# A change to a kernel

A Trainium2 kernel in raw Bass. Each change is traced through the code before it is run; then its result is given, and at the end why.

## The inputs

From the reference program:

~~~python
D_MODEL = 1024
BATCH = 1
SEQ = 512
DEPTH = 2
HEAD_DIM = 64
N_Q_HEADS = 8
N_KV_HEADS = 2
GQA_GROUP = N_Q_HEADS // N_KV_HEADS
ATTN_WIDTH = N_Q_HEADS * HEAD_DIM
KV_WIDTH = N_KV_HEADS * HEAD_DIM
N_CONV_GROUPS = 8
CONV_WIDTH = N_CONV_GROUPS * HEAD_DIM
MIX_WIDTH = ATTN_WIDTH + CONV_WIDTH
CONV_K = 3
WINDOW = 128
BLOCK = 128
D_FF = 2816
NORM_EPS = 1e-6
Q_END = ATTN_WIDTH
K_END = Q_END + KV_WIDTH
V_END = K_END + KV_WIDTH
CB_END = V_END + CONV_WIDTH
CC_END = CB_END + CONV_WIDTH
CH_END = CC_END + CONV_WIDTH
IN_WIDTH = CH_END
DEPTH_2 = 1
CONV_CH = D_MODEL // 2
CONV_WIDTH_2 = 31
MLA_HEADS = 8
QK_NOPE = D_MODEL // 16
QK_ROPE = D_MODEL // 32
V_DIM = D_MODEL // 16
Q_LORA = 3 * D_MODEL // 8
KV_LORA = D_MODEL // 4
N_BRANCH = 2
IN_COLS = 2 * CONV_CH + Q_LORA + KV_LORA + QK_ROPE + N_BRANCH * D_MODEL
MEM_LEN = 256
X_HEADS = 4
X_HEAD_DIM = D_MODEL // 8
D_FF_2 = 4 * D_MODEL
Q_BLOCK = 128
ROPE_THETA = 10000.0
EPS = 1e-6
_drawn_inputs = setup_inputs
def setup_inputs(seed=0):
    out = dict(first_inputs(seed))
    for name, value in second_inputs(seed + 1).items():
        if name != "x":
            out[name + "_2"] = value
    return out
def setup_inputs(seed=0):
    import zlib
    import numpy as np
    out = dict(_drawn_inputs(seed))
    spreads = {}
    factors = {'attn_sink': 4.452,
     'norm_mix_g_2': 6.8,
     'conv_b_2': 4.358,
     'conv_ln_g_2': 7.323,
     'conv_ln_b_2': 8.0,
     'q_norm_g_2': 8.0,
     'kv_norm_g_2': 8.0,
     'norm_xattn_g_2': 8.0,
     'norm_mem_g_2': 8.0,
     'norm_mlp_g_2': 10.12,
     'final_norm_g_2': 8.003}
    for name, (base, spread) in spreads.items():
        noise = np.random.default_rng([zlib.crc32(name.encode()), seed]).standard_normal(out[name].shape)
        drawn = base * np.exp(spread * noise) if base else spread * noise
        out[name] = __import__('jax').numpy.asarray(drawn.astype(out[name].dtype))
    for name, factor in factors.items():
        out[name] = (out[name] * factor).astype(out[name].dtype)
    return out
~~~

## The kernel

This version passes the check below. Parts that the changes do not touch are left out, as marked.

~~~python
from collections import namedtuple
from contextlib import ExitStack
import concourse.bass as bass
from concourse import mybir
P = 128
ALU = mybir.AluOpType
ACT = mybir.ActivationFunctionType
AX = mybir.AxisListType
F32 = mybir.dt.float32
F32R = mybir.dt.float32r
ds = bass.ds
RING = 4
AHEAD = 3
UNIT = 8 * P
LANDED = 64
MASKED = 1e30
def build(nc, t, out):
    S, D = t["x"].shape[1:]
    L, _, FF = t["ffn1_wg"].shape
    KC = D // P
    TB = S // P
    FC = FF // P
    EPS = 1e-6
# ... lines 24 to 27 left out
    CC = CW // P
# ... lines 29 to 37 left out
    QC, KVC = QL // P, KVL // P
# ... lines 39 to 45 left out
    FP = FF2 // P // 2
# ... lines 47 to 54 left out
    QT = S // 2
# ... lines 56 to 63 left out
        for grp, (f0, f1) in enumerate(groups[1:]):
# ... lines 65 to 79 left out
    MGROUPS = [(0, 6), (6, 12), (12, 18), (18, 24), (24, 2 * FP)]
    MFAST = (2 * FP - MPLAIN) // 2
# ... lines 82 to 86 left out
    with ctx:
        def sem(name):
            return ctx.enter_context(nc.semaphore(name))
        LINE, ROW = 64, 512
        base = (nc.sbuf_base + LINE - 1) // LINE * LINE
        at = [base]
# ... lines 93 to 100 left out
        ones = sb("ones", P)
# ... lines 102 to 104 left out
        fin = sb("fin", 2 * TB)
        aligned(4 * S)
        x = sb("x", KC * S)
        X_AT = at[0]
# ... lines 109 to 111 left out
        whi = sb("whi", RING * UNIT, F32R)
        wlo = sb("wlo", RING * UNIT, F32R)
        P2_AT = at[0]
        inv = sb("inv", S)
        acc = sb("acc", S)
# ... lines 117 to 122 left out
        gains = sb("gains", 13 * KC)
# ... lines 124 to 143 left out
        tmp = [sb(f"tmp{i}", S) for i in range(4)]
# ... lines 145 to 167 left out
        at[0] = region
# ... lines 169 to 171 left out
        at[0] = region
# ... lines 173 to 185 left out
        assert at[0] <= top, (at[0] - top)
        at[0] = region
        gate_a = sb("gate_a", KC * S)
        latf = sb("latf", (QC + KVC) * S, off=at[0])
        a2h = sb("a2h", CC * S, F32R)
        a2l = sb("a2l", CC * S, F32R)
        sq7 = sb("sq7", KC * S, off=at[0])
# ... lines 193 to 196 left out
        gate_d = sb("gate_d", (QC + KVC) * S, off=at[0])
        lath = sb("lath", (QC + KVC) * S, F32R)
        chi = sb("chi", CC * S, F32R, off=at[0])
        latl = sb("latl", (QC + KVC) * S, F32R)
        zpad = sb("zpad", CC * ZW)
        clo = sb("clo", CC * S, F32R, off=at[0])
        zc = sb("zc", CC * S)
        lsq = sb("lsq", (QC + KVC) * S, off=at[0])
# ... lines 205 to 208 left out
        assert at[0] <= nc.sbuf_usable_end, (at[0], nc.sbuf_usable_end)
        gate = [gate_a[:, i * S:(i + 1) * S] for i in range(KC)] + [gate_b8[:, :]] \
            + [zpad[:, i * ZW + PADZ:(i + 1) * ZW] for i in (0, 2)] + [gate_d[:, i * S:(i + 1) * S] for i in range(5)]
        at[0] = x.manual_sbuf_range[0]
        v2st = sb("v2st", 2 * TB * S, F32R)
        v2_half = lambda i, e: v2st[:, 2 * i * S:2 * (i + 1) * S].rearrange("p (h n) -> p h n", n=P)[:, :, e * HD:(e + 1) * HD]
        mgh, mgl = xhi, xlo
        at[0] = X_AT
# ... lines 217 to 219 left out
        at[0] = region
        xbh = sb("xbh", KC * S, F32R)
        xbl = sb("xbl", KC * S, F32R)
        memr = sb("memr", MB * D)
        mscr = sb("mscr", MB * D, off=at[0])
# ... lines 225 to 232 left out
        assert at[0] <= nc.sbuf_usable_end, (at[0], nc.sbuf_usable_end)
        at[0] = region
        a3h = sb("a3h", H3 * S, F32R)
        a3l = sb("a3l", H3 * S, F32R)
        at[0] = region
        at[0] = top
        xg = sb("xg", KC * S, off=X_AT)
        at[0] = region + 2 * FP * S * 4
        assert at[0] + 2 * KC * S * 2 <= nc.sbuf_usable_end, at[0]
        yout = sb("yout", 2 * TB * 512, off=at[0])
        bank = [ctx.enter_context(nc.psum_tensor(f"bank{i}", [P, 512], F32)) for i in range(3)]
        psS = ctx.enter_context(nc.psum_tensor("psS", [P, 1024], F32))
        psT = ctx.enter_context(nc.psum_tensor("psT", [P, 1024], F32))
        psO = ctx.enter_context(nc.psum_tensor("psO", [P, 512], F32))
        gate_b = [bank[0], psS[:, 0:512]]
        up_b = [bank[1], bank[2]]
# ... lines 249 to 255 stand in the diff
        v3_b = [bank[0], bank[1]]
        tap_b = bank[2][:, :]
# ... lines 258 to 264 stand in the diff
        s_hi = sem("weights_hi_ready")
        s_split = sem("weights_split")
        s_used = sem("weights_used")
        s_first = sem("first_params_landed")
        s_par2 = sem("params2_landed")
        s_rows = sem("param_rows_turned")
        s_gn = sem("params_in_columns")
# ... lines 272 to 276 left out
        s_x = sem("x_ready")
# ... lines 278 to 281 left out
        s_ss = sem("sum_of_squares")
        s_var = sem("variance_ready")
        s_rt = sem("root_ready")
# ... lines 285 to 390 left out
        d_oh = sem("cross_out_hi_ready")
        d_ol = sem("cross_out_lo_ready")
        m_r = sem("mlp_relu_done")
        m_sq = sem("mlp_squared")
        m_hi = sem("mlp_hi_ready")
        m_lo = sem("mlp_lo_ready")
        s_o = sem("out_scaled")
# ... lines 398 to 403 stand in the diff
        k_xh = sem("x_quarter_sums_hi_ready")
        k_xl = sem("x_quarter_sums_lo_ready")
        k_t = sem("weight_sums_made")
        k_h = sem("corner_weights_hi_ready")
        k_lo = sem("fast_weights_lo_ready")
        k_pe = sem("fast_product_done")
        k_sn = sem("fast_partial_copied")
# ... lines 411 to 431 left out
        C_XO = C_X3 + len(ORDER3)
        C_MLP = C_XO + KC // 2
        WINDOWS_AT = MPLAIN + 1
        MLAST_AT = WINDOWS_AT + 4 * MFAST
        assert (C_MLP + WINDOWS_AT) % RING == 0
        FIRST_G, FIRST_ADD = sum(net.fast for net in NETS), 2 * L * ADDS
        FINAL1, LATQ, LATKV, FIRSTN, LNVAR, XATTN, MLPN, FINAL2 = range(3 * L, 3 * L + 8)
        SUM7, SUMQ, SUMKV, SUMLN = range(FINAL1 + 1, FINAL1 + 5)
        G67, GX, GM, G6, GF, GMEM, G7 = range(3 * L, 3 * L + 7)
# ... lines 441 to 458 left out
        early = [bank[0][:, :], bank[1][:, :], down_b[0], down_b[1], bank[2][:, :],
                 bank[0][:, :], bank[1][:, :], down_b[0], down_b[1], bank[0][:, :]]
        bank_of = dict(zip(FRONT, early))
        bank_of[("hq", 0)], bank_of[("hk", 0)] = bank[1][:, :], down_b[1]
        bank_of[("a", 2)], bank_of[("g", 2)] = bank[0][:, :], down_b[0]
# ... lines 464 to 469 left out
        def hidden(tile):
            s = tile % MHT
            if s < HT:
                return chunk(hhi, s), chunk(hlo, s)
            return ((hid12h[:, :], hid12l[:, :]), (hid13h[:, :], hid13l[:, :]))[s - HT]
        mlp_tiles = lambda grp: MGROUPS[grp][1] - MGROUPS[grp][0]
# ... lines 476 to 478 left out
        def slot(c):
            return c % RING
        def wcols(buf, c, k, n=P):
            a = slot(c) * UNIT + k * P
            return buf[:, a:a + n]
        def chunk(buf, c, lo=0, n=S):
            return buf[:, c * S + lo:c * S + lo + n]
# ... lines 486 to 492 stand in the diff
            cs = slice(i * (D // 2), (i + 1) * (D // 2))
            eng.dma_start(xin[:, :].rearrange("p (i d) -> p i d", i=TB)[:, :, cs],
                          t["x"].rearrange("o (i p) d -> p (o i) d", p=P)[:, :, cs]).then_inc(s_xin[i], 16)
        def unit_of(kind, i):
            return C_IN + ORDER.index((kind, i))
        def cross_unit(kind, i):
# ... lines 499 to 509 left out
        def _(sp):
            def slot_free(c, q):
                sp.wait_ge(s_split, q + (c + 1))
            def dst(c, k0, k1):
                a = slot(c) * UNIT
                return raw[:, a + k0 * P:a + k1 * P].rearrange("p (k n) -> p k n", n=P)
# ... lines 516 to 518 left out
            def cols(w, l, k0, k1, j0):
                v = w[ds(l, 1), k0 * P:k1 * P, ds(j0, P)]
                return v.rearrange("o (k p) n -> p (o k) n", p=P)
            def ffn(c0, q0, l, nf, wg, wu, wd):
                net = NETS[nf]
                PLAIN, FAST, GROUPS, SIDES, LAST_AT = net.plain, net.fast, net.groups, net.sides, net.last_at
                def down_rows(u, grp, m):
                    load(c0 + u, q0, cols(wd, l, GROUPS[grp][0], GROUPS[grp][1], m * P))
                def side_rows(w, i):
# ... lines 528 to 532 left out
                    for grp, m in chunks:
                        ks = [k for g_, m_, k in unit if m_ == m]
                        k0 = GROUPS[grp][0] + ks[0]
                        sp.dma_start(dst(c, at_k, at_k + len(ks)), cols(wd, l, k0, k0 + len(ks), m * P)
# ... lines 537 to 597 left out
            first = {"a": A0, "g": GT0, "q": CQ0, "kv": CKV0, "gate": GL0}
            vw = t["w_ukv_2"][0].rearrange("(k p) (h t n) -> p k h t n", p=P, t=2, n=HD)
            for j, (kind, i) in enumerate(ORDER):
                c = C_IN + j
                if kind in first:
                    load(c, 0, c2(w, 0, KC, first[kind] + i * P))
                    if (kind, i) == ("kv", 1):
                        sp.wait_ge(s_x, (FINAL1 + 1) * KC)
# ... lines 606 to 661 left out
            def mlp_side_rows(w, i):
# ... lines 663 to 666 left out
                for j, (grp, m) in enumerate(chunks):
                    ks = [k for g_, m_, k in MSIDES[w, i] if (g_, m_) == (grp, m)]
                    k0 = MGROUPS[grp][0] + ks[0]
# ... lines 670 to 684 left out
            for i in range(TB):
                for hf in range(2):
                    sp.wait_ge(s_oc[hf], i + 1)
                sp.dma_start(ov[:, i, :], yout[:, i * D:(i + 1) * D]).then_inc(s_out[i % 2], 16)
            for i in range(2):
                sp.wait_ge(s_out[i], 16 * TB // 2)
        @block.tensor
        def _(pe):
            def unit(c, q, dest, tiles, rhs_hi, rhs_lo, start=True, stop=True, ready=None):
                pe.wait_ge(s_split, q + (c + 1 + RING))
# ... lines 695 to 767 left out
            def ffn(c0, q0, N, nf, sum_at):
# ... lines 769 to 856 left out
                def last_down(m, k0, k1):
                    n, f0 = tiles_in(-1), GROUPS[-1][0]
# ... lines 859 to 879 left out
            def scores(l, s):
                blk, g = s // 2, s % 2
                n = P if blk == 0 else 2 * P
                k0 = max(blk - 1, 0) * P
# ... lines 884 to 1010 left out
            def project(h, part):
                c = unit_of("head", h)
                dest, k0, n, l0 = (bank_of[("hq", h)], 0, QC, 0) if part == "q" else (bank_of[("hk", h)], QC, KVC, QC)
# ... lines 1014 to 1218 left out
            def cross_v(j):
                c = cross_unit("v", j)
                pe.wait_ge(s_split, c + 1 + RING)
# ... lines 1222 to 1255 left out
            def cross_out(m, heads):
                c, i = C_XO + m // 2, m % 2
                pe.wait_ge(s_split, c + 1 + RING)
# ... lines 1259 to 1269 left out
            pe.wait_ge(s_sq, (FINAL1 + 2) * KC)
            pe.matmul(psO[:, :], ones[:, :], acc[:, :], start=True, stop=True).then_inc(s_ss, 1)
            cross_q(0, lambda k: pe.wait_ge(s_xl, (FINAL1 + 1) * KC + k + 1))
# ... lines 1273 to 1314 left out
            def mlp_sum():
                pe.wait_ge(s_sq, (FINAL1 + 3) * KC)
                pe.matmul(psO[:, :], ones[:, :], acc[:, :], start=True, stop=True).then_inc(s_ss, 1)
# ... lines 1318 to 1329 left out
            def mlp_side(w, i):
                for j, (grp, m, k) in enumerate(MSIDES[w, i]):
# ... lines 1332 to 1336 left out
                    if m == 0:
                        pe.wait_ge(m_lo, MGROUPS[grp][0] + k + 1)
                    a, dest = (2 * i + 1) * UNIT + j * P, side_b[r % 3]
                    hh, hl = hidden(MGROUPS[grp][0] + k)
                    pe.matmul(dest, whi[:, a:a + P], hh, start=k == 0, stop=False)
                    pe.matmul(dest, whi[:, a:a + P], hl, start=False, stop=False)
                    mm = pe.matmul(dest, wlo[:, a:a + P], hh, start=False, stop=k == mlp_tiles(grp) - 1)
                return mm
            def mlp_window(w):
                c, g = C_MLP + WINDOWS_AT + 4 * w, FIRST_G + w
                bank_a, bank_c, bank_d = bank[0][:, :], bank[1][:, :], psT[:, 0:S]
# ... lines 1348 to 1360 left out
                mlp_terms(bank_a, whi, wlo, 0, mlp_summed(1), False, True).then_inc(k_pe, 1)
# ... lines 1362 to 1365 left out
                mlp_terms(bank_c, whi, wlo, S, mlp_summed(0), True, True).then_inc(s_used, 1)
                pe.wait_ge(k_lo, 4 * g + 4)
                pe.wait_ge(k_sn, SN_AT(w) + 2)
                mlp_terms(bank_a, whi, wlo, 2 * UNIT, mlp_summed(2), False, True).then_inc(k_pe, 1)
# ... lines 1370 to 1372 left out
                mlp_terms(bank_a, whi, wlo, 2 * UNIT + S, mlp_corner(4, QT), False, True).then_inc(s_used, 1)
                pe.wait_ge(s_split, c + 3 + RING)
                pe.wait_ge(k_ev, EV_AT(w) + 3)
                mlp_terms(bank_c, dwh, dwl, 0, mlp_summed(3), False, True).then_inc(k_pe, 1)
                pe.wait_ge(s_split, c + 4 + RING)
                mlp_side(w, 1).then_inc(s_used, 1)
            def mlp_last(m, k0, k1):
                c, (f0, f1) = C_MLP + MLAST_AT + m, MGROUPS[-1]
                for k in range(k0, k1):
                    hh, hl = hidden(f0 + k)
                    pe.matmul(down_b[m % 2], wcols(whi, c, k), hh, start=k == 0, stop=False)
                    pe.matmul(down_b[m % 2], wcols(whi, c, k), hl, start=False, stop=False)
                    mm = pe.matmul(down_b[m % 2], wcols(wlo, c, k), hh, start=False, stop=k == f1 - f0 - 1)
                if k1 == f1 - f0:
                    mm.then_inc(s_used, 1)
            for f in range(MPLAIN):
                if f == 0:
                    two_units_by_terms(C_MLP, mlp_b, FINAL1 + 2, mlp_sum)
                elif f >= 2:
                    if f >= 4:
                        pe.wait_ge(m_r, f - 3)
                    unit(C_MLP + f, 0, mlp_b[f % 4], KC, *xk())
            pe.wait_ge(s_split, C_MLP + MPLAIN + 1 + RING)
            mlp_side(-1, 1).then_inc(s_used, 1)
            for w in range(MFAST):
                mlp_window(w)
            n = mlp_tiles(-1)
            pe.wait_ge(k_ev, EV_AT(MFAST) - 6)
            pe.wait_ge(k_xa, FIRST_ADD + (len(MGROUPS) - 1) * KC - 2)
            for k0, k1 in ((0, n - 1), (n - 1, n)):
                pe.wait_ge(m_lo, MGROUPS[-1][0] + k1)
# ... lines 1404 to 1433 stand in the diff
            def split(c, q, tiles=8):
                act.wait_ge(landed[slot(c)], q * (LANDED // RING) + LANDED * (c // RING + 1))
                if q + c >= RING:
                    act.wait_ge(s_used, q + (c - RING + 1))
                if HEAD_TILES.get(q + c) == QC + KVC:
                    act.wait_ge(s_kw, 16 * (sorted(HEAD_TILES).index(c) // 2 + 1))
                a, n = slot(c) * UNIT, HEAD_TILES.get(q + c, tiles) * P
                act.activation(whi[:, a:a + n], raw[:, a:a + n], ACT.Copy).then_inc(s_hi, 1)
            def root(N, dest=inv, v=var):
                act.wait_ge(s_var, N + 1)
                act.activation(dest[:, :], v[:, :], ACT.Abs_reciprocal_sqrt).then_inc(s_rt, 1)
            def squares_hi(N):
                act.wait_ge(s_sq, N * KC + KC)
                act.activation(acch[:, :], acc[:, :], ACT.Copy).then_inc(s_nh, 1)
            def x_hi(N, m, dest=xhi):
                act.wait_ge(s_x, N * KC + m + 1)
                act.activation(dest[:, ds(m * S, S)], x[:, ds(m * S, S)], ACT.Copy,
                               scale=gains[:, ds(N * KC + m, 1)]).then_inc(s_xh, 1)
            def ffn(c0, q0, N, nf):
# ... lines 1453 to 1465 left out
                def sums_hi(j, i):
                    c, g = c0 + 4 * (PLAIN + j), G0 + j
                    if i:
                        act.wait_ge(s_split, q0 + c + 1 + RING)
# ... lines 1470 to 1495 left out
                def gained(i):
                    act.wait_ge(k_xs, 16 * nf + 4 * i)
                    for h in range(2):
                        m = i + 4 * h
                        e = act.activation(xg2[:, h * S:(h + 1) * S], chunk(x, m), ACT.Copy, scale=gains[:, ds(N * KC + m, 1)])
                    e.then_inc(k_xg, 1)
                def quarters_hi(i):
                    act.wait_ge(k_xs, 16 * nf + 4 * i + 4)
                    act.activation(xsh[:, i * 4 * QT:(i + 1) * 4 * QT], xsum[:, :], ACT.Copy).then_inc(k_xh, 1)
# ... lines 1505 to 1530 left out
                def fast_window(w):
# ... lines 1532 to 1538 left out
                    act.activation(part[0][:, 0:QT], bank[0][:, 0:QT], ACT.Copy).then_inc(k_sn, 1)
# ... lines 1540 to 1547 left out
                    act.activation(part_f[0][:, :], bank[0][:, 0:QT], ACT.Copy).then_inc(k_sn, 1)
# ... lines 1549 to 1551 left out
                    act.activation(part[1][:, 0:QT], bank[0][:, 0:QT], ACT.Copy).then_inc(k_sn, 1)
# ... lines 1553 to 1571 left out
                for m in range(KC):
                    ahead(LAST_AT + m + AHEAD)
                    x_hi(N + 1, m)
                    if m == 0:
                        act.activation(acc[:, :], chunk(x, m), ACT.Square).then_inc(s_sq, 1)
# ... lines 1577 to 1580 left out
            def mix(l, q, N):
# ... lines 1582 to 1591 left out
                for i in range(5):
# ... lines 1593 to 1595 left out
                    if i == 2:
                        act.wait_ge(s_vt, l + 1)
                        act.activation(vhi[:, :], psT[:, 0:S], ACT.Copy).then_inc(s_vh, 1)
# ... lines 1599 to 1611 left out
                for u in range(3 * CC + 1):
                    if 0 <= u - 3 < STEPS1:
# ... lines 1614 to 1617 left out
                        act.activation(yhi[rows, 0:4 * S].rearrange("p (c n) -> p c n", c=4)[:, :, blk * P:(blk + 1) * P],
                                       psO[rows, :].rearrange("p (c n) -> p c n", c=4), ACT.Copy).then_inc(a_oh, 1)
                    if 0 <= u - 2 < STEPS1:
# ... lines 1621 to 1623 left out
                        act.activation(pthi[:, 0:n], psT[:, 0:n], ACT.Copy).then_inc(a_th, 1)
# ... lines 1625 to 1634 left out
                    if u % 3 == 0 and u >= 3:
                        i = u // 3 - 1
                        act.wait_ge(c_u, l * CC + i + 1)
                        act.activation(cy[i % 2][:, :], upad[i % 2][:, 2:2 + S], ACT.Copy,
                                       scale=cw1[:, ds(l * (3 * CC) + 2 * CC + i, 1)]).then_inc(c_t2, 1)
# ... lines 1640 to 1695 left out
            for m in range(KC):
                act.activation(chunk(sq7, m), chunk(x, m), ACT.Square,
                               scale=gains[:, G6 * KC + m:G6 * KC + m + 1]).then_inc(s_q7, 1)
# ... lines 1699 to 1747 left out
            def scaled_hi(k):
# ... lines 1749 to 1753 left out
                act.activation(chunk(xhi, k), chunk(gate_a, k), ACT.Copy,
                               scale=gains[:, FINAL1 * KC + k:FINAL1 * KC + k + 1]).then_inc(s_xsh, 1)
# ... lines 1756 to 1826 left out
            for s in range(SLOTS):
# ... lines 1828 to 1855 left out
                if s == LN_Y:
                    for i in range(CC):
                        z = chunk(zc, i)
                        act.wait_ge(s_ly, i + 1)
                        act.activation(z, z, ACT.Silu, bias=cvec[:, 2 * CC + i:2 * CC + i + 1],
                                       scale=cvec[:, CC + i:CC + i + 1]).then_inc(s_lc, 1)
# ... lines 1862 to 1867 left out
                if s >= 2:
# ... lines 1869 to 1872 left out
                    act.activation(chunk(a2h, hh // 2)[rows].rearrange("p (i n) -> p i n", n=P)[:, i1:i2 + 1:i2 - i1, :],
                                   psO[0:HD, 0:2 * P].rearrange("p (i n) -> p i n", n=P), ACT.Copy).then_inc(a_oh, 1)
# ... lines 1875 to 1877 left out
                if 1 <= s <= MLA_STEPS:
                    act.wait_ge(a_tt, ATT1 + s)
                    act.activation(pt2h[:, :], psT[:, 0:(TB + 1) * P], ACT.Copy).then_inc(a_th, 1)
# ... lines 1881 to 1883 left out
            for m in range(KC):
                split(C_MRG + m + AHEAD, 0)
                act.wait_ge(s_mg, m + 1)
                act.activation(chunk(mgh, m), tmp[2 + m % 2][:, :], ACT.Copy, scale=0.5).then_inc(s_mgh, 1)
            for m in range(KC):
                split(C_OUT + m + AHEAD, 0)
                if m == 0:
# ... lines 1891 to 1896 left out
                    act.activation(st2[:, 20:22], st2[:, 18:20], ACT.Sqrt).then_inc(s_vh, 1)
                if m in (3, 6):
                    r = m // 6
                    act.wait_ge(s_vt, L + r + 1)
                    for i in range(4):
                        cc = 4 * r + i
                        act.activation(mth[:, cc * ML:(cc + 1) * ML], psS[:, i * ML:(i + 1) * ML], ACT.Copy,
                                       scale=gains[:, GMEM * KC + cc:GMEM * KC + cc + 1]).then_inc(s_mh, 1)
# ... lines 1905 to 1921 left out
            def cross_hi(h):
                act.wait_ge(d_tt, h + 1)
                act.activation(pt3h[h % 2][:, :], psT[:, :], ACT.Copy).then_inc(d_th, 1)
            def cross_head_out(h):
                act.wait_ge(d_pv, h + 1)
                act.activation(chunk(a3h, h), psO[:, :], ACT.Copy).then_inc(d_oh, 1)
# ... lines 1928 to 1964 left out
            def cross_square(m):
                if m >= 2:
                    act.wait_ge(s_sq, (FINAL1 + 2) * KC + max(m - 1, 2))
# ... lines 1968 to 1984 left out
            def mlp_sums_hi(j, i):
                c, g = C_MLP + WINDOWS_AT + 4 * j, FIRST_G + j
                if i:
                    act.wait_ge(s_split, c + 1 + RING)
# ... lines 1989 to 2003 left out
            def mlp_ahead(u):
                if u == MPLAIN:
                    split(C_MLP + u, 0, len(MSIDES[-1, 1]))
                elif u < MLAST_AT + KC:
                    split(C_MLP + u, 0)
            def mlp_gained(i):
                act.wait_ge(k_xs, 16 * (2 * L) + 4 * i)
                for h in range(2):
                    m = i + 4 * h
                    e = act.activation(xg2[:, h * S:(h + 1) * S], chunk(x, m), ACT.Copy,
                                       scale=gains[:, (FINAL1 + 2) * KC + m:(FINAL1 + 2) * KC + m + 1])
                e.then_inc(k_xg, 1)
            def mlp_quarters_hi(i):
                act.wait_ge(k_xs, 16 * (2 * L) + 4 * i + 4)
                act.activation(xsh[:, i * 4 * QT:(i + 1) * 4 * QT], xsum[:, :], ACT.Copy).then_inc(k_xh, 1)
            def mlp_square(f, src, dest):
# ... lines 2020 to 2022 left out
                act.activation(hidden(f)[0], dest[:, :], ACT.Copy).then_inc(m_hi, 1)
            def mlp_window(w):
# ... lines 2025 to 2044 left out
                else:
                    for j in range(AHEAD - 1):
                        mlp_ahead(MLAST_AT + j)
                act.wait_ge(s_used, C_MLP + WINDOWS_AT + 4 * w + 3)
                act.wait_ge(k_ev, EV_AT(w) + 4)
                act.activation(part[1][:, 0:QT], bank[0][:, QT:S], ACT.Copy).then_inc(k_sn, 1)
                if on:
                    mlp_sums_hi(w + 1, 1)
                else:
                    mlp_ahead(MLAST_AT + AHEAD - 1)
# ... lines 2055 to 2066 left out
                    mlp_quarters_hi(MLP_QUARTERS_AT[f])
            mlp_corner_hi(0)
            mlp_square(MPLAIN - 2, tmp[0], tmp[2])
            mlp_sums_hi(0, 0)
            mlp_whole_hi(0, 0)
            mlp_square(MPLAIN - 1, tmp[1], tmp[3])
            mlp_sums_hi(0, 1)
# ... lines 2074 to 2091 stand in the diff
                dve.wait_ge(s_hi, q + c + 1)
                a, n = slot(c) * UNIT, HEAD_TILES.get(q + c, tiles) * P
                dve.tensor_tensor(wlo[:, a:a + n], raw[:, a:a + n], whi[:, a:a + n].bitcast(F32),
                                  ALU.subtract).then_inc(s_split, 1)
            def variance(N, total, n, sums=None, v=var):
                dve.wait_ge(s_ss, (N if sums is None else sums) + 1)
                dve.tensor_scalar(v[:, :], total, 1.0 / n, EPS, ALU.mult, ALU.add).then_inc(s_var, 1)
            def inverse(N, dest=inv):
                variance(N, psO[:, :], D)
                newton(N, dest)
            def newton(N, dest, v=var):
                dve.wait_ge(s_rt, N + 1)
# ... lines 2104 to 2109 left out
            def squares_lo(N):
                dve.wait_ge(s_nh, N)
                dve.tensor_tensor(accl[:, :], acc[:, :], acch[:, :].bitcast(F32), ALU.subtract).then_inc(s_nl, 1)
            def x_lo(N, m, lo=xlo, hi=xhi):
                dve.wait_ge(s_xh, N * KC + m + 1)
                dve.scalar_tensor_tensor(lo[:, ds(m * S, S)], x[:, ds(m * S, S)], gains[:, ds(N * KC + m, 1)],
                                         hi[:, ds(m * S, S)].bitcast(F32), ALU.mult, ALU.subtract).then_inc(s_xl, 1)
            def ffn(c0, q0, N, nf):
# ... lines 2118 to 2122 left out
                quarter = [slice(0, QT), slice(QT, S)]
# ... lines 2124 to 2129 left out
                def weight_sums(j):
# ... lines 2131 to 2134 left out
                    first = raw[:, 0:2 * UNIT].rearrange("p (u n) -> p u n", u=2)[:, :, 0:S]
                    dve.tensor_tensor(tw[:, S:3 * S].rearrange("p (u n) -> p u n", u=2),
                                      raw[:, UNIT:2 * UNIT].rearrange("p (u n) -> p u n", u=2), first, ALU.subtract).then_inc(k_t, 1)
# ... lines 2138 to 2140 left out
                    dve.tensor_tensor(tw[:, 3 * S:4 * S], raw[:, S:UNIT], tw[:, 0:S], ALU.subtract).then_inc(s_split, 1)
                def sums_lo(j, i):
                    dve.wait_ge(s_hi, q0 + c0 + 4 * (PLAIN + j) + 1 + 2 * i)
                    a = 2 * i * UNIT
                    dve.tensor_tensor(wlo[:, a:a + UNIT], tw[:, i * UNIT:(i + 1) * UNIT], whi[:, a:a + UNIT].bitcast(F32),
                                      ALU.subtract).then_inc(k_lo, 1)
                def whole_lo(j, i):
                    dve.wait_ge(s_hi, q0 + c0 + 4 * (PLAIN + j) + 2 + 2 * i)
                    a, b_, n = (2 * i + 1) * UNIT, (2 + i) * UNIT, side_cols(j, i)
                    dve.tensor_tensor(wlo[:, a:a + n], raw[:, b_:b_ + n], whi[:, a:a + n].bitcast(F32),
                                      ALU.subtract).then_inc(s_split if i else k_lo, 1)
                def last_lo(j):
                    dve.wait_ge(k_h, 2 * (G0 + j) + 2)
                    dve.tensor_tensor(dwl[:, :], raw[:, UNIT + S:2 * UNIT], dwh[:, :].bitcast(F32), ALU.subtract).then_inc(s_split, 2)
# ... lines 2155 to 2221 left out
                def fast_window(w):
# ... lines 2223 to 2230 left out
                    dve.tensor_tensor(tmp[1][:, t1], psT[:, 0:QT], part[0][:, 0:QT], ALU.add).then_inc(k_ev, 1)
# ... lines 2232 to 2241 left out
                    dve.tensor_tensor(tmp[3][:, t2], bank[1][:, 0:QT], part[1][:, 0:QT], ALU.add).then_inc(k_ev, 1)
# ... lines 2243 to 2248 left out
                    dve.tensor_tensor(tmp[1][:, t2], bank[0][:, 0:QT], inv[:, t2], ALU.mult).then_inc(k_ev, 1)
# ... lines 2250 to 2256 left out
                    dve.tensor_tensor(tmp[3][:, t1], bank[1][:, 0:QT], part_f[0][:, :], ALU.add).then_inc(k_ev, 1)
# ... lines 2258 to 2270 left out
                for m in range(KC):
                    ahead(LAST_AT + m + AHEAD)
                    dve.wait_ge(s_used, q0 + c0 + LAST_AT + m + 1)
                    dve.scalar_tensor_tensor(chunk(x, m), down_b[m % 2], 0.5, chunk(x, m), ALU.mult, ALU.add).then_inc(s_x, 1)
                    x_lo(N + 1, m)
                    if m:
                        dve.wait_ge(s_sqm, N * (KC - 1) + m)
                        dve.wait_ge(s_sq, (N + 1) * KC + m)
                        dve.tensor_tensor(acc[:, :], acc[:, :], tmp[m % 2][:, :], ALU.add).then_inc(s_sq, 1)
# ... lines 2280 to 2750 left out
            def cross_lo(h):
                dve.wait_ge(d_th, h + 1)
                dve.tensor_tensor(pt3l[h % 2][:, :], psT[:, :], pt3h[h % 2][:, :].bitcast(F32), ALU.subtract).then_inc(d_tl, 1)
            def cross_head_out(h):
                dve.wait_ge(d_oh, h + 1)
                dve.tensor_tensor(chunk(a3l, h), psO[:, :], chunk(a3h, h).bitcast(F32), ALU.subtract).then_inc(d_ol, 1)
# ... lines 2757 to 2801 left out
            def cross_add(j):
                for i in range(2):
# ... lines 2804 to 2808 left out
                    dve.tensor_tensor(chunk(x, m), xo_b[m], chunk(x, m), ALU.add).then_inc(s_x, 1)
# ... lines 2810 to 2828 left out
            def mlp_weight_sums(j):
                c, g = C_MLP + WINDOWS_AT + 4 * j + 1, FIRST_G + j
                dve.wait_ge(landed[slot(c)], LANDED * (c // RING + 1))
                first = raw[:, 0:2 * UNIT].rearrange("p (u n) -> p u n", u=2)[:, :, 0:S]
                dve.tensor_tensor(tw[:, S:3 * S].rearrange("p (u n) -> p u n", u=2),
                                  raw[:, UNIT:2 * UNIT].rearrange("p (u n) -> p u n", u=2), first, ALU.subtract).then_inc(k_t, 1)
# ... lines 2835 to 2837 left out
                dve.tensor_tensor(tw[:, 3 * S:4 * S], raw[:, S:UNIT], tw[:, 0:S], ALU.subtract).then_inc(s_split, 1)
            def mlp_sums_lo(j, i):
                dve.wait_ge(s_hi, C_MLP + WINDOWS_AT + 4 * j + 1 + 2 * i)
# ... lines 2841 to 2843 left out
            def mlp_whole_lo(j, i):
                dve.wait_ge(s_hi, C_MLP + WINDOWS_AT + 4 * j + 2 + 2 * i)
                a, b_, n = (2 * i + 1) * UNIT, (2 + i) * UNIT, len(MSIDES[j, i]) * P
                dve.tensor_tensor(wlo[:, a:a + n], raw[:, b_:b_ + n], whi[:, a:a + n].bitcast(F32),
                                  ALU.subtract).then_inc(s_split if i else k_lo, 1)
            def mlp_last_lo(j):
                dve.wait_ge(k_h, 2 * (FIRST_G + j) + 2)
                dve.tensor_tensor(dwl[:, :], raw[:, UNIT + S:2 * UNIT], dwh[:, :].bitcast(F32), ALU.subtract).then_inc(s_split, 2)
# ... lines 2852 to 2872 left out
            def mlp_side_adds(w, i):
                ends = mlp_side_ends(w, i)
                if ends:
                    dve.wait_ge(s_used, C_MLP + WINDOWS_AT + 4 * w + 2 + 2 * i)
                for grp, m in ends:
                    dve.tensor_tensor(chunk(x, m), side_b[(grp * KC + m) % 3], chunk(x, m), ALU.add).then_inc(k_xa, 1)
            def mlp_hidden_lo(f, full):
                dve.wait_ge(m_hi, f + 1)
                hh, hl = hidden(f)
                dve.tensor_tensor(hl, full[:, :], hh.bitcast(F32), ALU.subtract).then_inc(m_lo, 1)
            def mlp_window(w):
# ... lines 2884 to 2889 left out
                dve.tensor_tensor(part[0][:, :], psT[:, 0:S], part[0][:, :], ALU.add).then_inc(k_ev, 1)
# ... lines 2891 to 2898 left out
                else:
                    mlp_ahead(MLAST_AT)
# ... lines 2901 to 2908 left out
                else:
                    mlp_ahead(MLAST_AT + 1)
                dve.wait_ge(s_used, c + 3)
                dve.wait_ge(k_sn, SN_AT(w) + 4)
                dve.tensor_tensor(tmp[1][:, t2], bank[0][:, 0:QT], part[1][:, t1], ALU.add).then_inc(k_ev, 1)
# ... lines 2914 to 2917 left out
                else:
                    mlp_ahead(MLAST_AT + 2)
# ... lines 2920 to 2929 left out
            def mlp_relu(f):
                dve.wait_ge(s_used, C_MLP + f + 1)
# ... lines 2932 to 2947 left out
            mlp_hidden_lo(MPLAIN - 2, tmp[2])
            mlp_whole_lo(0, 0)
            mlp_sums_lo(0, 1)
            mlp_last_lo(0)
            mlp_hidden_lo(MPLAIN - 1, tmp[3])
            for w in range(MFAST):
                mlp_window(w)
# ... lines 2955 to 2983 stand in the diff
                r = N if r is None else r
                for m in range(n):
                    pool.wait_ge(s_x, N * KC + m + 1)
                    xm = chunk(x, m)
                    if m == 0:
                        pool.tensor_tensor(acc[:, :], xm, xm, ALU.mult).then_inc(s_sq, 1)
                        continue
# ... lines 2991 to 2993 left out
                    pool.tensor_tensor(acc[:, :], acc[:, :], sqt[:, :], ALU.add).then_inc(s_sq, 1)
# ... lines 2995 to 3039 left out
            pool.tensor_tensor(acc[:, :], chunk(sq0, 0), chunk(sq0, 1), ALU.add).then_inc(s_sq, 2)
            for m in range(2, 4):
                pool.wait_ge(s_q7, m + 1)
                pool.wait_ge(s_sq, m)
                pool.tensor_tensor(acc[:, :], acc[:, :], chunk(sq0, m), ALU.add).then_inc(s_sq, 1)
# ... lines 3045 to 3057 left out
            for cst in (C1, C2, C3):
                pool.wait_ge(s_ro, step)
                pool.tensor_scalar(acc[64:128, :], n, -cst, None, ALU.mult).then_inc(s_ro, 1)
                pool.wait_ge(s_ro, step + 1)
                pool.tensor_tensor(r, r, acc[64:128, :], ALU.add).then_inc(s_ro, 1)
# ... lines 3063 to 3076 left out
            pool.wait_ge(s_x, (FINAL1 + 1) * KC)
# ... lines 3078 to 3083 left out
            pool.wait_ge(s_inv, FINAL1 + 1)
# ... lines 3085 to 3087 left out
            def adds(share):
                for a in range(added[0], added[0] + share):
# ... lines 3090 to 3093 left out
                    pool.tensor_tensor(chunk(zc, i), chunk(zc, i), (acc, sqt)[a % 2][:, :], ALU.add).then_inc(s_pa, 1)
# ... lines 3095 to 3097 left out
            for s in range(SLOTS):
# ... lines 3099 to 3114 left out
                if s == LN_VAR + 1:
                    pool.wait_ge(s_inv, LNVAR + 1)
                    for i in range(CC):
                        pool.tensor_tensor(chunk(zc, i), chunk(zc, i), acc[:, :], ALU.mult).then_inc(s_ly, 1)
            squares(FINAL1 + 1)
            for h in range(H3):
# ... lines 3121 to 3123 left out
                pool.tensor_tensor(a, a, st[:, pc + 8:pc + 12].unsqueeze(2).to_broadcast([P, TB, ML]), ALU.mult).then_inc(d_pr, 1)
            r = FINAL1 + 2
            for m in range(1, KC):
                pool.wait_ge(s_sqm, (r - 1) * (KC - 1) + m + 1)
                if m == 1:
                    pool.tensor_tensor(acc[:, :], tmp[2][:, :], tmp[3][:, :], ALU.add).then_inc(s_sq, 2)
                    continue
                pool.wait_ge(s_sq, r * KC + m)
                pool.tensor_tensor(acc[:, :], acc[:, :], tmp[2 + m % 2][:, :], ALU.add).then_inc(s_sq, 1)
# ... lines 3133 to 3154 left out
~~~

## The check

Each version is built for the chip and then run in the instruction-level simulator with its race detector on. The run must end, and the outputs must be finite and agree with the reference within bounds. A version can fail by a data race, a semaphore race, a deadlock, NaN or inf, wrong values, a read of memory that it has not written, or a refusal by the build. The simulator fills memory that was never written with NaN and refuses most reads of bytes that still belong to an earlier tile. The race detector takes semaphore waits and drains, with what follows from them, as order. Queue order serves between TensorE's matmuls and transposes, except in the row-tile case below; on another engine it does not order a compute instruction's write after an earlier compute instruction's read, whatever the distance. It also counts as data races, when nothing orders them, two engines on one PSUM bank and 32-partition quadrant, reads included; two matmuls from different row tiles of one tiling mode into one bank and quadrant; and two Pool instructions in which different Q7 cores both read or both write the same 16 partitions, the cores being counted from each operand's start partition. A wait on an engine's compute instruction covers its earlier compute instructions. Most reads of SBUF or PSUM bytes last written under another tensor's name are refused, padding included.

## Change 1, to the kernel above

~~~diff
--- before.py
+++ after.py
@@ -249,7 +249,8 @@
         down_b = [psT[:, 0:512], psT[:, 512:1024]]
         wo_b = down_b + [psO[:, :]]
         side_b = [psS[:, 0:512], psS[:, 512:1024], down_b[1]]
-        out_b = [bank[0][:, :], bank[1][:, :], bank[2][:, :], psS[:, 0:512], psS[:, 512:1024]] + down_b + [psO[:, :]]
+        out_b = [bank[0][:, :], bank[1][:, :], bank[2][:, :], psS[:, 0:512]] + down_b + [psS[:, 512:1024], psO[:, :]]
+        half_b = {0: down_b[1][:, 0:QT], QT: psS[:, 512:512 + QT]}
         xo_b = [bank[0][:, :], bank[1][:, :], bank[2][:, :], psS[:, 0:512]] + down_b + [psS[:, 512:1024], psO[:, :]]
         q3_b = [bank[2], bank[0], bank[1], bank[2]]
         k3_b = [bank[0], bank[1], bank[2], bank[0]]
@@ -258,7 +259,7 @@
         x_b = down_b + [psO[:, :], psS[:, 512:1024], bank[1][:, :], bank[2][:, :], psS[:, 0:512], down_b[0]]
         v2_b = [psS[:, 0:512], psS[:, 512:1024], psO[:, :], down_b[0]]
         mg_b, mc_b = [bank[2][:, :], bank[1][:, :]], [psS[:, 0:512], bank[0][:, :]]
-        sum_b = [psS[:, 0:1], psS[:, 512:513], psT[:, 0:1], psO[:, 0:1]]
+        sum_b = [bank[2][:, 0:1], bank[2][:, 1:2], psS[:, 0:1], psO[:, 0:1]]
         def b(ap):
             return ap[:, :] if not isinstance(ap, bass.AP) else ap
         landed = [sem(f"landed{i}") for i in range(RING)]
@@ -398,6 +399,7 @@
         s_ot = sem("out_transposed")
         s_oc = [sem(f"out_scaled_by_{e}") for e in ("vector", "scalar")]
         s_fv = sem("final_variance_step")
+        s_half = sem("last_unit_half_done")
         k_xa = sem("ffn_group_added")
         k_xg = sem("x_with_gain_ready")
         k_xs = sem("x_quarter_sums_made")
@@ -486,7 +488,7 @@
         PAR1, PAR2 = 6, 11
         GN0, GN1, GN2 = 2, 6, 11
         FIRST = (0, 4, 6)
-        TURNED = [(0, 0), (0, 1), (0, 2), (1, 0), (1, 1), (1, 2), (0, 3), (1, 3)]
+        TURNED = [(0, 0), (0, 1), (1, 0), (1, 1), (0, 2), (1, 2), (0, 3), (1, 3)]
         NROW1, NROW2 = 9 * KC - KC + 3 * CC * L, 4 * KC + 3 * CC + QC + KVC
         ln_sq = (tmp[2], tmp[3], acc, sqt)
         def x_half(eng, i):
@@ -1404,30 +1406,57 @@
                 for m in range(2):
                     pe.wait_ge(s_split, C_MLP + MLAST_AT + m + 1 + RING)
                     mlp_last(m, k0, k1)
-            for m in range(2, KC):
+            for m in range(2, KC - 1):
                 pe.wait_ge(s_x, (FINAL1 + 3) * KC + m - 1)
                 pe.wait_ge(s_split, C_MLP + MLAST_AT + m + 1 + RING)
                 mlp_last(m, 0, n)
+            def mlp_last_half(t0, k0, k1):
+                c, f0 = C_MLP + MLAST_AT + KC - 1, MGROUPS[-1][0]
+                for k in range(k0, k1):
+                    hh, hl = (a[:, t0:t0 + QT] for a in hidden(f0 + k))
+                    dest = half_b[t0]
+                    pe.matmul(dest, wcols(whi, c, k), hh, start=k == 0, stop=False)
+                    pe.matmul(dest, wcols(whi, c, k), hl, start=False, stop=False)
+                    mm = pe.matmul(dest, wcols(wlo, c, k), hh, start=False, stop=k == n - 1)
+                return mm
+            def square_sum(j, a, first):
+                return pe.matmul(sum_b[j], a[:, j * P:(j + 1) * P], ones[:, 0:1], start=first, stop=not first)
             def turn_out(hf, i):
                 for c in range(4):
                     m = 4 * hf + c
                     mm = pe.transpose(out_b[hf * TB + i][:, c * P:(c + 1) * P],
                                       xg[:, m * S + i * P:m * S + (i + 1) * P], ident[:, :])
                 mm.then_inc(s_ot, 1)
+            pe.wait_ge(s_x, (FINAL1 + 3) * KC + KC - 2)
+            pe.wait_ge(s_split, C_MLP + MLAST_AT + KC + RING)
+            mlp_last_half(0, 0, n).then_inc(s_half, 1)
+            mlp_last_half(QT, 0, n // 2)
             pe.wait_ge(s_sq, (FINAL1 + 4) * KC - 1)
-            for j in range(TB):
-                pe.matmul(sum_b[j], acc[:, j * P:(j + 1) * P], ones[:, 0:1], start=True, stop=False)
+            for j in (2, 3):
+                square_sum(j, acc, True)
+            pe.wait_ge(s_fv, 2)
+            for j in (0, 1):
+                square_sum(j, acc, True)
+                mm = square_sum(j, tmp[0], False)
+            mm.then_inc(s_ss, 1)
+            mlp_last_half(QT, n // 2, n).then_inc(s_used, 1)
             pe.wait_ge(s_o, 4)
             for hf, i in TURNED[:2]:
                 turn_out(hf, i)
-            pe.wait_ge(s_fv, 1)
-            for j in range(TB):
-                mm = pe.matmul(sum_b[j], tmp[0][:, j * P:(j + 1) * P], ones[:, 0:1], start=False, stop=True)
+            pe.wait_ge(s_fv, 8)
+            for j in (2, 3):
+                mm = square_sum(j, tmp[0], False)
             mm.then_inc(s_ss, 1)
-            turn_out(*TURNED[2])
+            pe.wait_ge(s_x, (FINAL1 + 3) * KC + KC - 1)
             pe.wait_ge(s_o, KC)
-            pe.wait_ge(s_fv, 2)
-            for hf, i in TURNED[3:]:
+            for hf, i in TURNED[2:4]:
+                turn_out(hf, i)
+            pe.wait_ge(s_fv, 3)
+            turn_out(*TURNED[4])
+            pe.wait_ge(s_o, KC + 1)
+            turn_out(*TURNED[5])
+            pe.wait_ge(s_fv, 9)
+            for hf, i in TURNED[6:]:
                 turn_out(hf, i)
         @block.scalar
         def _(act):
@@ -2074,18 +2103,33 @@
             mlp_last_hi(0)
             for w in range(MFAST):
                 mlp_window(w)
+            def with_gain(m, t0=0, w=S):
+                act.activation(chunk(xg, m, t0, w), chunk(x, m, t0, w), ACT.Copy,
+                               scale=gains[:, GF * KC + m:GF * KC + m + 1]).then_inc(s_o, 1)
             for m in range(KC):
                 mlp_ahead(MLAST_AT + m + AHEAD)
-                act.wait_ge(s_x, (FINAL1 + 3) * KC + m + 1)
-                act.activation(chunk(xg, m), chunk(x, m), ACT.Copy,
-                               scale=gains[:, GF * KC + m:GF * KC + m + 1]).then_inc(s_o, 1)
-            act.wait_ge(s_fv, 2)
-            act.activation(fin[:, TB:2 * TB], fin[:, 0:TB], ACT.Sqrt).then_inc(s_rt, 1)
-            act.wait_ge(s_fv, 6)
-            for i in range(TB):
+                if m < KC - 1:
+                    act.wait_ge(s_x, (FINAL1 + 3) * KC + m + 1)
+                    with_gain(m)
+            def final_root(h):
+                act.wait_ge(s_fv, (3, 9)[h])
+                act.activation(fin[:, TB + 2 * h:TB + 2 * h + 2], fin[:, 2 * h:2 * h + 2], ACT.Sqrt).then_inc(s_rt, 1)
+            def written(i):
                 act.wait_ge(s_ot, TURNED.index((1, i)) + 1)
                 act.activation(yout[:, i * D + 512:(i + 1) * D], out_b[TB + i], ACT.Copy,
                                scale=fin[:, TB + i:TB + i + 1]).then_inc(s_oc[1], 1)
+            act.wait_ge(s_fv, 1)
+            with_gain(KC - 1, 0, QT)
+            final_root(0)
+            act.wait_ge(s_x, (FINAL1 + 4) * KC)
+            with_gain(KC - 1, QT, QT)
+            act.wait_ge(s_fv, 7)
+            written(0)
+            final_root(1)
+            written(1)
+            act.wait_ge(s_fv, 13)
+            written(2)
+            written(3)
         @block.vector
         def _(dve):
             def split(c, q, tiles=8):
@@ -2955,29 +2999,50 @@
             mlp_side_adds(MFAST - 1, 1)
             for m in range(KC):
                 mlp_ahead(MLAST_AT + m + AHEAD)
-                dve.wait_ge(s_used, C_MLP + MLAST_AT + m + 1)
-                dve.tensor_tensor(chunk(x, m), down_b[m % 2], chunk(x, m), ALU.add).then_inc(s_x, 1)
-            x7 = chunk(x, KC - 1)
-            dve.wait_ge(s_x, (FINAL1 + 4) * KC)
-            dve.tensor_tensor(tmp[0][:, :], x7, x7, ALU.mult).then_inc(s_fv, 1)
-            v, y = fin[:, 0:TB], fin[:, TB:2 * TB]
-            dve.wait_ge(s_ss, FINAL2 + 1)
-            dve.tensor_scalar(v[:, 0:2], psS[:, :].rearrange("p (a n) -> p a n", a=2)[:, :, 0], 1.0 / D, EPS, ALU.mult, ALU.add)
-            dve.tensor_scalar(v[:, 2:3], sum_b[2], 1.0 / D, EPS, ALU.mult, ALU.add)
-            dve.tensor_scalar(v[:, 3:4], sum_b[3], 1.0 / D, EPS, ALU.mult, ALU.add).then_inc(s_fv, 1)
-            dve.wait_ge(s_rt, FINAL2 + 1)
-            dve.reciprocal(y, y).then_inc(s_fv, 1)
-            dve.wait_ge(s_fv, 3)
-            dve.tensor_tensor(v, v, y, ALU.mult).then_inc(s_fv, 1)
-            dve.wait_ge(s_fv, 4)
-            dve.scalar_tensor_tensor(v, v, -0.5, y, ALU.mult, ALU.mult).then_inc(s_fv, 1)
-            dve.wait_ge(s_fv, 5)
-            dve.scalar_tensor_tensor(y, v, 1.5, y, ALU.add, ALU.mult).then_inc(s_fv, 1)
-            dve.wait_ge(s_fv, 6)
-            for i in range(TB):
+                if m < KC - 1:
+                    dve.wait_ge(s_used, C_MLP + MLAST_AT + m + 1)
+                    dve.tensor_tensor(chunk(x, m), down_b[m % 2], chunk(x, m), ALU.add).then_inc(s_x, 1)
+            def last_added(t0):
+                x7 = chunk(x, KC - 1, t0, QT)
+                return dve.tensor_tensor(x7, half_b[t0], x7, ALU.add)
+            def last_squared(t0):
+                x7 = chunk(x, KC - 1, t0, QT)
+                dve.tensor_tensor(tmp[0][:, t0:t0 + QT], x7, x7, ALU.mult).then_inc(s_fv, 1)
+            def final_inverse(h):
+                v, y, at = fin[:, 2 * h:2 * h + 2], fin[:, TB + 2 * h:TB + 2 * h + 2], (3, 9)[h]
+                dve.wait_ge(s_rt, FINAL2 + 1 + h)
+                dve.reciprocal(y, y).then_inc(s_fv, 1)
+                dve.wait_ge(s_fv, at + 1)
+                dve.tensor_tensor(v, v, y, ALU.mult).then_inc(s_fv, 1)
+                dve.wait_ge(s_fv, at + 2)
+                dve.scalar_tensor_tensor(v, v, -0.5, y, ALU.mult, ALU.mult).then_inc(s_fv, 1)
+                dve.wait_ge(s_fv, at + 3)
+                dve.scalar_tensor_tensor(y, v, 1.5, y, ALU.add, ALU.mult).then_inc(s_fv, 1)
+            def written(i):
                 dve.wait_ge(s_ot, TURNED.index((0, i)) + 1)
                 dve.tensor_scalar(yout[:, i * D:i * D + 512], out_b[i], fin[:, TB + i:TB + i + 1], None,
                                   ALU.mult).then_inc(s_oc[0], 1)
+            dve.wait_ge(s_half, 1)
+            last_added(0).then_inc(s_fv, 1)
+            dve.wait_ge(s_fv, 1)
+            last_squared(0)
+            dve.wait_ge(s_ss, FINAL2 + 1)
+            dve.tensor_scalar(fin[:, 0:2], bank[2][:, 0:2], 1.0 / D, EPS, ALU.mult, ALU.add).then_inc(s_fv, 1)
+            final_inverse(0)
+            dve.wait_ge(s_used, C_MLP + MLAST_AT + KC)
+            last_added(QT).then_inc(s_x, 1)
+            dve.wait_ge(s_x, (FINAL1 + 4) * KC)
+            last_squared(QT)
+            dve.wait_ge(s_fv, 8)
+            written(0)
+            written(1)
+            dve.wait_ge(s_ss, FINAL2 + 2)
+            dve.tensor_scalar(fin[:, 2:3], sum_b[2], 1.0 / D, EPS, ALU.mult, ALU.add)
+            dve.tensor_scalar(fin[:, 3:4], sum_b[3], 1.0 / D, EPS, ALU.mult, ALU.add).then_inc(s_fv, 1)
+            final_inverse(1)
+            dve.wait_ge(s_fv, 13)
+            written(2)
+            written(3)
         @block.gpsimd
         def _(pool):
             def squares(N, r=None, n=KC, more=0):
~~~

### Trace

1. Hunks in order.
- `out_b` is reordered: psS high moves to index 6, the two psT banks to 4 and 5. `half_b` is new: psT columns 512:768 and psS columns 512:768.
- `sum_b` moves to bank[2] columns 0 and 1, psS column 0 and psO column 0.
- `s_half` is a new semaphore. `TURNED` is reordered.
- TensorE tail: unit m=7 is split into two token halves, and the sums are split into pairs (0,1) and (2,3).
- ScalarE tail: chunk 7 of `xg` is scaled in two halves, with two roots.
- VectorE tail: two adds, two squares, two inverses.

2. Is every new name defined first? `QT = S // 2` = 256 stands before the PSUM list, and `half_b` follows `down_b`. `n = mlp_tiles(-1)`: FF2 = 4096, FP = 16, last group (24, 32), so n = 8 and `n // 2` = 4. `hidden` gives two APs of width 512, each sliced to 256. `chunk(buf, c, lo, n)` matches `chunk(xg, m, t0, w)`. In the changed lines, PSUM is written by TensorE and read by VectorE and ScalarE only. Names and operands close.

3. Values of `s_fv`, all from VectorE in order: add half 0 gives 1, square 2, variance 3, inverse(0) 4 to 7, square half 1 gives 8, variance 9, inverse(1) 10 to 13. `final_inverse` with `at` 3 waits 4, 5, 6; with `at` 9 it waits 10, 11, 12. These agree with waits (3, 9), 7, 8, 13 on the other queues. `s_x` gets 7 in the loop and 1 from `last_added(QT)`, reaching (FINAL1+4)*KC. `s_o` gets 7, then 8, then 9 = KC+1. `s_ss` reaches FINAL2+1 and FINAL2+2, as does `s_rt`. `s_used` still gets one increment for m=7, from the QT half's end. Each of these tail counts has one incrementing engine here, so no wait can be met by a wrong increment.

4. Is half 0's bank free? psT high held m=5. TensorE waits `s_x` +6 (m=0..5 added) before `mlp_last_half(0, 0, n)`. The earlier m=6 waits +5, so m=4 has left psT low. VectorE reads psT low for m=6 while TensorE writes psT high: a different bank. Weights: `s_split ... KC + RING` covers unit m=7. Closed.

5. Is psS high free for the QT half? It served as `side_b[1]`, read by VectorE in `mlp_side_adds`, which precedes the loop that increments `s_x`; a wait on a later VectorE instruction covers it. Closed.

6. Do accumulation groups disturb one another? The Trainium skill's PSUM page says a first matmul clears written bits over its whole bank and touched quadrants, not the data. In bank[2], j=0 runs acc then tmp[0] to its end, and only then does j=1 start. Column 0 keeps its data and needs no further addition. Groups 2 and 3 stay open in psS low and psO; meanwhile TensorE writes bank[2], psS high, bank[0] and bank[1] only. The open QT half in psS high meets only sums in psS low, psO and bank[2]. All in separate banks. Closed.

7. Do the sums read the right data? `s_sq` at (FINAL1+4)*KC-1 gives acc over chunks 0..6. j=0,1 read tmp[0] columns 0:256, written by `last_squared(0)`, and TensorE waits `s_fv` 2. j=2,3 read columns 256:512 after `s_fv` 8. VectorE writes the second half of tmp[0] while TensorE may read only the first. Values are complete: eight chunks per token.

8. Banks of the turned tiles. (0,0) and (0,1) go to bank[0] and bank[1] after `s_o` 4. (1,0) goes to psT low after `s_x` +7, so m=6 is added. (1,1) goes to psT high; half 0 was read before `s_fv` 1, and TensorE has waited 8. (0,2) goes to bank[2] after `s_fv` 3, so the sums there are read. (1,2) goes to psS high after `s_o` 9, which ScalarE gives only after `s_x` is full, hence after the QT half was read. (0,3) and (1,3) go to psS low and psO after `s_fv` 9, covering both variance reads. Closed.

9. Are transposes fed in time? (1,0) and (1,1) need columns 0:256 of `xg` chunk 7: `s_o` 8. (1,2) and (1,3) need the second half: `s_o` 9. Readers: VectorE waits `s_ot` 1, 2, 5, 7; ScalarE waits 3, 4, 6, 8. Each bank has one reading engine. `s_oc` counts rise in i order, which the store loop expects.

10. Does the Newton step keep its order? The variance writes fin 0:2; ScalarE waits 3 and writes fin 4:6; VectorE waits `s_rt` before rewriting either. Each later VectorE step waits on the one before. `written(0)` takes fin 4 after `s_fv` 7 (ScalarE) or 8 (VectorE). Columns 2:4 and 6:8 are disjoint from those. `written(2)` on both engines waits 13. Closed.

11. Can the queues block one another? TensorE needs `s_fv` 2, which needs only `s_half`, already given. It then gives `s_ss`, finishes the QT half and needs `s_o` 4. ScalarE gives `s_o` 8 after `s_fv` 1, then root 0 after 3, so VectorE reaches 7, adds and squares (8). TensorE passes 8 and gives the second `s_ss`; `s_ot` 1 and 2 are already given. ScalarE passes 7, and `s_ot` 3 needs only `s_o` 8 and `s_x`; it then waits 9, which needs no ScalarE step. TensorE's `s_o` 9 is given before that. Root 1 leads to 13. No cycle.

12. What is written earlier than before? `xg` chunk 7, first half, is now written while TensorE still multiplies the QT half. `xg` starts at X_AT, over storage just after x. Could a hidden tile lie there? Chunks 0..6 of `xg` were already written while TensorE read all last-group hidden tiles, so those seven hold none. The placement of hid12 and hid13 is left out, so chunk 7 cannot be checked directly. Older TensorE reads are covered through `s_half`, `s_fv` 1.

13. Earlier writes of tmp[0] and x chunk 7 by VectorE: is queue order alone being used against earlier VectorE reads? VectorE waits `s_half`, and TensorE reached it by waiting `s_x` +6 from VectorE, so the reads before are covered. `last_squared(0)` also waits `s_fv` 1. ScalarE reads chunk 7 columns 0:256 while VectorE writes 256:512: disjoint. bank[2]'s earlier users in the MLP feed hidden tiles that TensorE waited for by `m_lo`. Closed on the printed lines.

14. No fault is found. The riskiest new access is the early half-write of `xg` chunk 7 beside running matmuls; `act.wait_ge(s_fv, 1)` orders it after everything before the QT half, and only an unseen placement could contradict it. The riskiest bank reuse, psS high, is closed by `pe.wait_ge(s_o, KC + 1)`. The forecast is a pass.

Verdict before the run: it passes the check (chance of passing: 85 in 100).

### Result

The version passed the check. It also gave the right result on a Trainium2 chip.

## Why change 1 passed

A near version failed with a data race:

~~~text
PsumBankConflict: PSUM bank conflict (core 0): DVE READ(psT) and the earlier PE WRITE(psT) both use PSUM bank 6, partitions 0-31, and nothing orders them: the earlier instruction is PE instruction #14140 and engine DVE is only synchronized with PE instructions through #14128.
Prior Instruction I-17805 :  PE Matmult out=[dt.float32@psT_set+768:[[1024, 128], [1, 256]]] in=[dt.float32r@hid13h_91_set+256:[[512, 128], [1, 256]], dt.float32r@wlo_59_set+3456:[[4096, 128], [1, 128]]] start_tensor_calc=False stop_tensor_calc=False tile_size=(128, 128) tile_position=(0, 0) 
[cut]
~~~

From that version to this one:

~~~diff
--- before.py
+++ after.py
@@ -250,5 +250,6 @@
         wo_b = down_b + [psO[:, :]]
         side_b = [psS[:, 0:512], psS[:, 512:1024], down_b[1]]
-        out_b = [bank[0][:, :], bank[1][:, :], bank[2][:, :], psS[:, 0:512], down_b[0], psS[:, 512:1024], down_b[1], psO[:, :]]
+        out_b = [bank[0][:, :], bank[1][:, :], bank[2][:, :], psS[:, 0:512]] + down_b + [psS[:, 512:1024], psO[:, :]]
+        half_b = {0: down_b[1][:, 0:QT], QT: psS[:, 512:512 + QT]}
         xo_b = [bank[0][:, :], bank[1][:, :], bank[2][:, :], psS[:, 0:512]] + down_b + [psS[:, 512:1024], psO[:, :]]
         q3_b = [bank[2], bank[0], bank[1], bank[2]]
@@ -1414,5 +1415,5 @@
                 for k in range(k0, k1):
                     hh, hl = (a[:, t0:t0 + QT] for a in hidden(f0 + k))
-                    dest = down_b[(KC - 1) % 2][:, t0:t0 + QT]
+                    dest = half_b[t0]
                     pe.matmul(dest, wcols(whi, c, k), hh, start=k == 0, stop=False)
                     pe.matmul(dest, wcols(whi, c, k), hl, start=False, stop=False)
@@ -3004,5 +3005,5 @@
             def last_added(t0):
                 x7 = chunk(x, KC - 1, t0, QT)
-                return dve.tensor_tensor(x7, down_b[(KC - 1) % 2][:, t0:t0 + QT], x7, ALU.add)
+                return dve.tensor_tensor(x7, half_b[t0], x7, ALU.add)
             def last_squared(t0):
                 x7 = chunk(x, KC - 1, t0, QT)
~~~

The weakest place is VectorE reading half 0 while TensorE starts half QT. `mlp_last_half(0, 0, n).then_inc(s_half, 1)` is followed at once by `mlp_last_half(QT, 0, n // 2)`; `dve.wait_ge(s_half, 1)` covers only the first, so `last_added(0)` can run beside the second.

What keeps it right is `half_b = {0: down_b[1][:, 0:QT], QT: psS[:, 512:512 + QT]}`: half 0 is in psT's upper bank, half QT in psS's upper bank. The check's text, and the Trainium skill's PSUM page, go by bank and 32-partition quadrant, so disjoint columns of one bank do not help.

The near version used `down_b[(KC - 1) % 2][:, t0:t0 + QT]`, one bank for both halves. Its message names a PE write at psT+768 from `hid13h` at +256, which is half QT, against a DVE read of psT, likely `last_added(0)`. The synchronized #14128 is likely the end of half 0: `n // 2` = 4 tiles of three matmuls give 12, reaching #14140. The wlo offset 3456 = 3 * 1024 + 3 * 128 fits k = 3, and `stop_tensor_calc=False` fits the unfinished half.

Reuse of psS's upper bank by (1, 2) waits on `pe.wait_ge(s_o, KC + 1)`, which follows the read of half QT through `s_x`.

The trace in hindsight. The forecast was right. 

The deciding pair was never set out. Step 1 records the two banks, step 6 tests half QT only against the sums, and step 8 tests the half 0 read only against the later transposes. The concurrent half 0 read and half QT write is therefore closed by step 1's facts, not by an argument, and step 14 ranks other accesses as riskiest.

Step 12 left open whether chunk 7 of `xg` overlies a hidden tile; the result shows no conflict there in the checked run. Step 13's account of bank[2]'s earlier users rested on left-out lines; the pass shows no conflict there but does not confirm the reason given.

To carry over. When a matmul unit is split so that one engine reads the first half while TensorE fills the second, check that the halves lie in different PSUM banks, since disjoint columns of one bank and quadrant still conflict.
